# A change to a kernel

A Trainium2 kernel in Tile. Each change is traced through the code before it is run; then its result is given, and at the end why.

## The inputs

From the reference program:

~~~python
D_MODEL = 1024
BATCH = 1
SEQ = 512
DEPTH = 2
GRID_W = 64
CTX_LEN = 256
N_MOD = 9
FFN_HIDDEN = 2816
NORM_EPS = 1e-6
ROPE_THETA = 10000.0
Q_BLOCK = 128
DIFF_HEADS = 4
DIFF_HD = 64
MLA_HEADS = 4
MLA_Q_RANK = 256
MLA_KV_RANK = 128
MLA_NOPE = 128
MLA_ROPE = 64
MLA_V = 128
MLA_SCALE = (MLA_NOPE + MLA_ROPE) ** -0.5
SSD_HEADS = 16
SSD_HD = 64
SSD_INNER = SSD_HEADS * SSD_HD
SSD_GROUPS = 4
SSD_STATE = 128
SSD_CONV = 5
SSD_CHUNK = 128
NA_HEADS = 8
NA_HD = 64
NA_WIN_R = 8
NA_WIN_C = 16
DIFF_W = DIFF_HEADS * 2 * DIFF_HD
MLA_OUT = MLA_HEADS * MLA_V
AB_SIZES = (DIFF_W, DIFF_W, DIFF_W, MLA_Q_RANK, MLA_KV_RANK, MLA_ROPE)
IN_AB = DIFF_W * 3 + MLA_Q_RANK + MLA_KV_RANK + MLA_ROPE
MIX_AB = DIFF_W + MLA_OUT
SSD_CONV_CH = SSD_INNER + 2 * SSD_GROUPS * SSD_STATE
NA_W = NA_HEADS * NA_HD
CD_SIZES = (SSD_INNER, SSD_CONV_CH, 2 * SSD_HEADS, NA_W, NA_W, NA_W)
IN_CD = SSD_INNER + SSD_CONV_CH + 2 * SSD_HEADS + 3 * NA_W
MIX_CD = SSD_INNER + NA_W
~~~

The reference program's inputs, by name, type and shape:

~~~text
x: float32 [1, 512, 1024]
c: float32 [1, 1024]
ctx: float32 [1, 256, 1024]
c_ctx: float32 [1024]
w_mod: float32 [2, 1024, 9216]
b_mod: float32 [2, 9216]
g_ffn1: float32 [2, 1024]
w_ffn1_in: float32 [2, 1024, 5632]
w_ffn1_out: float32 [2, 2816, 1024]
g_mix: float32 [2, 1024]
g_ffn2: float32 [2, 1024]
w_ffn2_in: float32 [2, 1024, 5632]
w_ffn2_out: float32 [2, 2816, 1024]
ab_w_in: float32 [1, 1024, 1984]
ab_lam_q1: float32 [1, 64]
ab_lam_k1: float32 [1, 64]
ab_lam_q2: float32 [1, 64]
ab_lam_k2: float32 [1, 64]
ab_g_subln: float32 [1, 128]
ab_g_q: float32 [1, 256]
ab_w_uq: float32 [1, 256, 768]
ab_g_kv: float32 [1, 128]
ab_w_ukv: float32 [1, 128, 1024]
ab_w_out: float32 [1, 1024, 1024]
cd_w_in: float32 [1, 1024, 4640]
cd_conv_w: float32 [1, 5, 2048]
cd_conv_b: float32 [1, 2048]
cd_dt_bias: float32 [1, 2, 16]
cd_a_log: float32 [1, 2, 16]
cd_d_skip: float32 [1, 2, 16]
cd_g_norm: float32 [1, 1024]
cd_rpb: float32 [1, 8, 15, 31]
cd_w_out: float32 [1, 1536, 1024]
g_final: float32 [1024]
~~~

## The kernel

This version passes the check below. Parts that the changes do not touch are left out, as marked.

~~~python
import math
from contextlib import ExitStack, nullcontext
import numpy as np
import concourse.bass as bass
import concourse.tile as tile
from concourse import mybir
F32 = mybir.dt.float32
F32R = mybir.dt.float32r
BF16 = mybir.dt.bfloat16
AF = mybir.ActivationFunctionType
ALU = mybir.AluOpType
AX = mybir.AxisListType
P = 128
D = 1024
KD = D // P
NX = 512
NC = 256
T = NX + NC
FF = 2816
NFT = FF // P
EPS = 1e-6
GRID_W = 64
SLOT = 774
NU = 39
STREAMS = ((0, 0, NX), (1, NX, NC))
FINE = ((0, 0, 256), (0, 256, 256), (1, NX, NC))
def fine(streams):
    return FINE if len(streams) == 2 else FINE[:2]
class Acc:
    def __init__(self, parts):
        self.parts = parts
    def at(self, m, c0, n):
        for (p0, ap) in self.parts:
            if p0 <= c0 and c0 + n <= p0 + ap.shape[-1]:
                return ap[:m, c0 - p0:c0 - p0 + n]
        raise AssertionError
    def pieces(self, total):
        out = []
        for (p0, ap) in self.parts:
            n = min(ap.shape[-1], total - p0)
            if n > 0:
                out.append((p0, n, ap[:, :n]))
        return out
MLA_SCALE = 192.0 ** -0.5
LAMBDA_INIT = 0.8 - 0.6 * math.exp(0.0)
ROT = [(i + 16) % 32 for i in range(32)]
CONST_COLS = 128 + 256 + 2 + 2
class Hybrid:
    def __init__(self, es, tc, a):
        self.tc, self.nc, self.a = tc, tc.nc, a
        pool = lambda n, b, **k: es.enter_context(tc.tile_pool(name=n, bufs=b, **k))
# ... lines 52 to 65 left out
    def u(self, n=T, dt=F32, name="u"):
        t = self.pu.tile([P, SLOT], dt, tag="u", name=name)
        return t[:, :n]
    def sm(self, n, name, bufs=None, dt=F32):
        k = {} if bufs is None else {"bufs": bufs}
        return self.psm.tile([P, n], dt, tag=f"sm_{name}", name=name, **k)
    def ps(self, name="ps"):
        return self.pps.tile([P, 1024], F32, tag="ps", name=name)
    def pb(self, name="pb"):
        return self.ppb.tile([P, 512], F32, tag="pb", name=name)
    def wraw(self, src):
        n = src.shape[-1]
        r = self.pwr.tile([P, 1024], F32, tag="wr", name="wraw")[:, :n]
        if self.held:
            self.held -= 1
            with self.tc.issue_after(self.gate.ins):
                self.nc.sync.dma_start(r, src)
        else:
            self.nc.sync.dma_start(r, src)
        return r
    def wload(self, src, pool=False):
        nc = self.nc
        n = src.shape[-1]
        r = self.wraw(src)
        H = self.pwh.tile([P, 1024], F32R, tag="wH", name="wH")[:, :n]
        L = self.pwh.tile([P, 1024], F32R, tag="wL", name="wL")[:, :n]
        nc.scalar.copy(H, r)
        (nc.gpsimd if pool else nc.vector).tensor_tensor(L, r, H.bitcast(F32), ALU.subtract)
        return H, L
    def wfeed(self, srcs):
        self.wsrcs.extend(srcs)
    def wahead(self, n):
        while len(self.wq) < n and self.wsrcs:
            self.wq.append(self.wload(self.wsrcs.pop(0)))
    def wtake(self, n):
        self.wahead(n)
        out, self.wq = self.wq[:n], self.wq[n:]
        return out
    def mm3(self, out, l, r, start, stop):
        mm = self.nc.tensor.matmul
        mm(out, l[0], r[0], start=start, stop=False)
        mm(out, l[0], r[1], start=False, stop=False)
        mm(out, l[1], r[0], start=False, stop=stop)
    def acc2(self, name):
        return Acc([(0, self.ps(name))])
    def acc2b(self, name):
        return Acc([(0, self.pb(name)), (NX, self.pb(name))])
    def accs(self, n, name):
        return [self.acc2(name) if i < 2 else self.acc2b(name) for i in range(n)]
    def proj_k(self, blocks, streams, rhs, nk, ready):
        for k in range(nk):
            next(ready)
            for acc, (WH, WL), w0, wk, m in blocks:
                lo = w0 + wk * k
                for (s, c0, n) in streams:
                    self.mm3(acc.at(m, c0, n), (WH[:, lo:lo + m], WL[:, lo:lo + m]),
                             (rhs[0][k][:, c0:c0 + n], rhs[1][k][:, c0:c0 + n]), k == 0, k == nk - 1)
    def proj(self, blocks, streams, rhs, nk, ks=None):
        for (s, c0, n) in streams:
            for k in ks or range(nk):
                for acc, (WH, WL), w0, wk, m in blocks:
                    lo = w0 + wk * k
                    self.mm3(acc.at(m, c0, n), (WH[:, lo:lo + m], WL[:, lo:lo + m]),
                             (rhs[0][k][:, c0:c0 + n], rhs[1][k][:, c0:c0 + n]), k == 0, k == nk - 1)
    def split(self, src, H, L, pool=False):
        nc = self.nc
        nc.scalar.copy(H, src)
        (nc.gpsimd if pool else nc.vector).tensor_tensor(L, src, H.bitcast(F32), ALU.subtract)
    def stacked(self, f, n, key, name):
        nc = self.nc
        S = [self.u(n, F32R, name + "S") for _ in range(2)]
        L = self.u(n, F32R, name + "L")
        for e in range(2):
            r, o = slice(64 * e, 64 * e + 64), slice(64 - 64 * e, 128 - 64 * e)
            nc.scalar.copy(S[e][r], f[r])
            nc.vector.tensor_tensor(L[r], f[r], S[e][r].bitcast(F32), ALU.subtract)
            nc.gpsimd.dma_start(S[e][o], (S[e] if key else L)[r])
        return S, L
    def score2(self, outs, q, k, qs, chunks):
        mm = self.nc.tensor.matmul
        for c0, ks in chunks:
            n = ks.stop - ks.start
            for e, out in outs:
                mm(out[:, c0:c0 + n], q[0][e][:, qs], k[0][e][:, ks], start=True, stop=False)
            for e, out in outs:
                r = slice(64 * e, 64 * e + 64)
                mm(out[:, c0:c0 + n], q[0][e][r, qs], k[1][r, ks], start=False, stop=True)
    def evac_split(self, src, H, L, scale=None):
        nc = self.nc
        if scale is None:
            nc.scalar.copy(H, src)
            nc.vector.tensor_tensor(L, src, H.bitcast(F32), ALU.subtract)
        else:
            nc.scalar.activation(H, src, AF.Identity, scale=scale)
            nc.vector.scalar_tensor_tensor(L, src, scale, H.bitcast(F32), ALU.mult, ALU.subtract)
    def tick(self, n):
        self.due += n
        while self.due >= 1 and self.bg:
            self.due -= 1
            self.bg.pop(0)()
        self.due = min(self.due, 1.0)
    def spawn(self, gen):
        if next(gen, self) is not self:
            self.active.append(gen)
    def step(self):
        stages = list(reversed(self.active))
        for g in stages:
            if next(g, self) is self:
                self.active.remove(g)
            self.fill_some(self.share / len(stages))
    def pipeline(self, items):
        for it in items:
            if callable(it):
                it()
            else:
                if it is not None:
                    self.active.append(it)
                self.step()
        while self.active:
            self.step()
    def fill_until(self, cond):
        while not cond():
            self.credit -= next(self.filler, 0.0)
# ... lines 189 to 201 left out
    def load(self):
        nc, a = self.nc, self.a
        c = self.pc
        self.cst = c.tile([P, CONST_COLS], F32, name="cst")
# ... lines 206 to 210 left out
        self.x = c.tile([P, KD, T], F32, name="x")
        self.bmod = c.tile([P, 2, 9, KD], F32, name="bmod")
        nc.scalar.dma_start(self.bmod, a["bmod"])
        self.gcol = c.tile([P, 7, KD], F32, name="gcol")
        nc.scalar.dma_start(self.gcol, a["gcol"])
        self.neghalf = c.tile([P, 8], F32, name="neghalf")
        nc.gpsimd.memset(self.neghalf, -0.5)
        self.mod = [c.tile([P, 9, KD, 2], F32, name=f"mod{l}") for l in range(2)]
        self.gsc = c.tile([P, 6, KD, 2], F32, name="gsc")
        self.half = c.tile([P, 4, KD, 2], F32, name="half")
    def load_small(self):
        nc, a, c = self.nc, self.a, self.pc
        self.absmall = c.tile([P, 8], F32, name="absmall")
        nc.scalar.dma_start(self.absmall, a["absmall"])
        self.convw = c.tile([P, 16, 6], F32, name="convw")
        nc.scalar.dma_start(self.convw, a["convw"])
        self.rows = c.tile([P, 3, 32], F32, name="rows")
        nc.scalar.dma_start(self.rows, a["cdrows"].unsqueeze(0).to_broadcast((P, 3, 32)))
    def load_x(self):
        for k in range(KD):
            self.nc.sync.dma_start(self.x[:, k], self.a["xT"][:, k])
    def silu_c(self):
        nc, a = self.nc, self.a
        cc = self.sm(KD * 2, "ccol", 1)
        nc.scalar.dma_start(cc, a["ccol"])
        self.sc = self.pc.tile([P, KD, 32], F32, name="sc")
        nc.gpsimd.memset(self.sc, 0.0)
        nc.scalar.activation(self.sc[:, :, 0:2], cc.rearrange("p (k s) -> p k s", s=2), AF.Silu)
    def silu_rows(self):
        nc, a = self.nc, self.a
        self.cb = []
        for s in range(2):
            row = []
            for h in range(2):
                t = self.u(512, name="cb")
                nc.scalar.dma_start(t, a["crow"][s:s + 1, h * 512:(h + 1) * 512].to_broadcast((P, 512)))
                nc.scalar.activation(t, t, AF.Silu)
                row.append(t)
            self.cb.append(row)
    def mod_load(self, dt):
        self.wmod[dt] = []
        for k0, nk in ((0, 3), (3, 3), (6, 2)):
            r = self.u(nk * 256, name="wmod")
            self.gate = self.nc.sync.dma_start(r, self.a["wmodA"][dt][:, k0 * 256:(k0 + nk) * 256])
            self.wmod[dt].append((k0, nk, r))
    def mod_first(self, dt):
        nc = self.nc
        acc = self.pb("modacc")
# ... lines 259 to 271 left out
    def gscale(self, l, which, dt=None):
        sl = slice(0, KD) if dt is None else slice(dt, dt + 1)
        n = sl.stop - sl.start
        gi = which * 2 + l
        ns = 1 if l == 1 and which == 2 else 2
        self.nc.vector.scalar_tensor_tensor(
            self.gsc[:, gi, sl, :ns], self.mod[l][:, 3 * which + 1, sl, :ns], 1.0,
            self.gcol[:, gi, sl].unsqueeze(2).to_broadcast([P, n, ns]), ALU.add, ALU.mult)
    def half_scale(self, l, which):
        i = l * 2 + which
        ns = 1 if l == 1 and which == 1 else 2
        self.nc.vector.tensor_scalar(self.half[:, i, :, :ns], self.mod[l][:, 2 + 6 * which, :, :ns], 0.5, None, ALU.mult)
# ... lines 284 to 287 left out
        acc = self.sm(4, "modp", 4)
# ... lines 289 to 296 left out
    def queue_mods(self, l, js):
        self.silu_rows()
        both = lambda j: l == 0 or j < 5
        for j in js:
            for dt in range(KD):
                self.bg.append(lambda l=l, j=j, dt=dt: self.mod_block(l, j, dt, (0, 1) if both(j) else (0,)))
            if j % 3 == 1:
                self.bg.append(lambda l=l, j=j: self.gscale(l, j // 3))
            elif j in (2, 8):
                self.bg.append(lambda l=l, j=j: self.half_scale(l, j // 6))
# ... lines 307 to 321 left out
    def spread(self, r, n):
        bc = self.pb("bc") if n <= 512 else self.ps("bc")
        for t in range(n // P):
            self.nc.tensor.transpose(bc[:, t * P:(t + 1) * P], r[:, t:t + 1].to_broadcast([P, P]), self.ident)
        return bc[:, :n]
    def norm_begin(self, apart):
        self.acc = self.u(T, name="acc")
        self.sql = self.u(T, name="sql") if apart else None
    def norm_add(self, k, c0, n):
        nc = self.nc
        x, sl = self.x[:, k, c0:c0 + n], slice(c0, c0 + n)
        if k == 0:
            nc.scalar.activation(self.acc[:, sl], x, AF.Square)
        elif k == KD - 1 and self.sql is not None:
            nc.scalar.activation(self.sql[:, sl], x, AF.Square)
        else:
            sq = self.u(n, name="sq")
            nc.scalar.activation(sq, x, AF.Square)
            nc.vector.tensor_tensor(self.acc[:, sl], self.acc[:, sl], sq, ALU.add)
    def norm_next(self, l, which, streams):
        self.nrm = (l, which, fine(streams))
        self.hH = self.hL = None
        self.stats = {}
    def norm_stat(self, ci):
        s, c0, n = self.nrm[2][ci]
        self.stats[ci] = self.rstd((self.acc,) if self.sql is None else (self.acc, self.sql), c0, n, D, EPS)
    def norm_apply(self, ci):
# ... lines 349 to 363 left out
        def scaled(k):
            ts[k] = self.u(n, name="nt")
            nc.vector.scalar_tensor_tensor(ts[k], self.x[:, k, c0:c0 + n], self.gsc[:, gidx, k, s:s + 1], bc, ALU.mult, ALU.mult)
        for k in range(2):
            scaled(k)
        for k in range(KD):
            t, shift = ts.pop(k), self.mod[l][:, shift_j, k, s:s + 1]
            H, L = self.hH[k][:, c0:c0 + n], self.hL[k][:, c0:c0 + n]
# ... lines 372 to 388 left out
    def norm_first(self):
# ... lines 390 to 394 left out
        def scaled(k):
            t = self.u(T, name="nt")
            for (s, c0, n) in STREAMS:
                self.mark = nc.vector.scalar_tensor_tensor(t[:, c0:c0 + n], self.x[:, k, c0:c0 + n], self.gsc[:, 0, k, s:s + 1],
                                                           bc[:, c0:c0 + n], ALU.mult, ALU.mult)
            return t
        def ready():
# ... lines 402 to 405 left out
            for k in range(KD):
# ... lines 407 to 415 left out
                for (s, c0, n) in STREAMS:
                    H = self.hH[k][:, c0:c0 + n]
# ... lines 418 to 421 left out
    def resid(self, acc, d, ch, scal, norm):
        s, c0, n = ch
        xs = self.x[:, d, c0:c0 + n]
        self.nc.vector.scalar_tensor_tensor(xs, acc.at(P, c0, n), scal[:, d, s:s + 1], xs, ALU.mult, ALU.add)
        if norm and n == 256 and d >= KD - 3:
            self.norm_add(d, c0, n)
# ... lines 428 to 459 left out
    def ffn_feed(self, l, which):
        win, wout = self.a[f"win{l}{which}"], self.a[f"wout{l}{which}"]
        f0 = 0
        for nf in (8, 7, 7):
            self.wfeed([win[2 * f0 + j] for j in range(2 * nf)])
            self.wfeed([wout[d][:, f0 * P:(f0 + nf) * P] for d in range(KD)])
            f0 += nf
    def ffn(self, l, which, streams, rate, norm, feed, ready=None):
# ... lines 468 to 471 left out
        for gi, nf in enumerate((8, 7, 7)):
# ... lines 473 to 476 left out
            while i < len(order):
                head = gi == 0 and i == 0
                take = order[i:i + (3 if head else 1)]
                i += len(take)
                if head and ready is not None:
                    next(ready)
                accs = self.accs(len(take), "pgu")
                with self.tc.issue_after(self.mark.ins) if head and ready is not None else nullcontext():
                    blocks = [(acc, w, 0, P, P) for acc, w in zip(accs, self.wtake(len(take)))]
                if not head:
                    self.wahead(1)
                if head and ready is not None:
                    self.proj_k(blocks, streams, (self.hH, self.hL), KD, ready)
                    self.held = 6
# ... lines 491 to 494 left out
                if head:
                    self.wahead(1)
                    if ready is not None:
                        self.queue_mods(0, range(2, 9))
                for acc, (f, half) in zip(accs, take):
                    if half == 0:
                        s = pend[f] = self.u(n, name="sg")
                        for (c0, w, ap) in acc.pieces(n):
                            nc.scalar.activation(s[:, c0:c0 + w], ap, AF.Silu)
                    else:
                        g = pend.pop(f)
                        for (c0, w, ap) in acc.pieces(n):
                            nc.vector.tensor_tensor(g[:, c0:c0 + w], g[:, c0:c0 + w], ap, ALU.mult)
                        H, L = self.u(n, F32R, "gH"), self.u(n, F32R, "gL")
                        self.split(g, H, L, pool=True)
                        gH.append(H)
                        gL.append(L)
                    self.tick(self.rate)
            if gi == 2:
                feed()
            self.out_proj(nf, (gH, gL), streams, self.half[:, 2 * l + which], norm if gi == 2 else None)
            f0 += nf
    def rope(self, acc, dst, scale):
        nc = self.nc
        for (c0, n, ap) in acc.pieces(T):
            nc.scalar.activation(dst[:, c0:c0 + n], ap, AF.Copy, scale=scale)
        rot = self.u(NX, name="rot")
        nc.vector.stream_shuffle(rot, dst[:, :NX], mask=ROT)
        nc.vector.tensor_tensor(rot, rot, self.rsin, ALU.mult)
        nc.vector.tensor_tensor(dst[:, :NX], dst[:, :NX], self.rcos, ALU.mult)
        nc.vector.tensor_tensor(dst[:, :NX], dst[:, :NX], rot, ALU.add)
    def rope_split(self, src, scale, name, put):
        f = self.u(T, name="ropef")
        self.rope(src, f, scale)
        yield
        put(self.stacked(f, T, name == "k", name))
    def softmax_parts(self, ps, cols):
        nc = self.nc
        nm = self.sm(1, "nm")
        nc.vector.tensor_reduce(nm, ps[:, :cols], op=ALU.max, axis=AX.X, negate=True)
        p = self.u(cols, name="p")
        s = self.sm(1, "psum")
        nc.scalar.activation(p, ps[:, :cols], AF.Exp, bias=nm, scale=1.0, accum_out=s)
        r = self.sm(1, "rsum")
        nc.vector.reciprocal(r, s)
        return p, r, s
    def transposes(self, src, n, out):
        for t in range(n):
            self.nc.tensor.transpose(out[:, t * P:(t + 1) * P], src[:, t * P:(t + 1) * P], self.ident)
    def head_values(self, vp, t, out):
        nc = self.nc
        for hd in range(4):
            src = vp[:, hd * P:(hd + 1) * P]
            if (hd + t) % 2:
                nc.vector.tensor_copy(out[hd][:, t], src)
            else:
                nc.scalar.copy(out[hd][:, t], src)
    def key_chunks(self, qt):
        return ((0, NX), (NX, NC)) if qt < 4 else ((NX, NC),)
    def mixer_ab(self):
        nc, a = self.nc, self.a
        h = (self.hH, self.hL)
        rt = self.u(NX, name="rcos")
        nc.sync.dma_start(rt, a["rope"][:, 0])
        self.rcos = rt
        rt = self.u(NX, name="rsin")
        nc.sync.dma_start(rt, a["rope"][:, 1])
        self.rsin = rt
        small = self.absmall
# ... lines 564 to 572 left out
        nlam = self.pc.tile([P, 1], F32, name="nlam")
        nc.vector.scalar_tensor_tensor(nlam, le[:, 1:2], LAMBDA_INIT, le[:, 0:1], ALU.subtract, ALU.subtract)
        def block(i):
            w = self.wtake(1)[0]
            self.wahead(1)
            p = self.acc2("pq")
            self.proj([(p, w, 0, P, P)], STREAMS, h, KD)
            return p
        qk = {}
        def head_block(hd, which, acc=None):
            put = lambda v: qk.__setitem__((hd, which), v)
            acc = block(2 * hd + which) if acc is None else acc
            yield from self.rope_split(acc, 1.0 if which else 0.125, "qk"[which], put)
        cat = [None] * 8
        nc.vector.tensor_scalar(small[:, 4:5], small[:, 0:1], 1.0 - LAMBDA_INIT, None, ALU.mult)
        def to_cat(o, gcol, idx):
            H, L = self.u(T, F32R, "catH"), self.u(T, F32R, "catL")
            for (_, c0, n) in STREAMS:
                pt = self.pb("pt")
                self.transposes(o[:, c0:c0 + n], n // P, pt)
                self.evac_split(pt[:, :n], H[:, c0:c0 + n], L[:, c0:c0 + n], gcol)
            cat[idx] = (H, L)
        def turned(p, n):
            at = self.u(n * P, name="at")
            for t0 in range(0, n, 4):
                m = min(4, n - t0)
                pt = self.pb("pt")
                self.transposes(p[:, t0 * P:], m, pt)
                nc.scalar.copy(at[:, t0 * P:(t0 + m) * P], pt[:, :m * P])
            return at
        def pv(at, kts, v, hd):
            po = self.pb("po")
            for i, kt in enumerate(kts):
                nc.tensor.matmul(po[:, :P], at[:, i * P:(i + 1) * P], v[hd][:, kt],
                                 start=i == 0, stop=i == len(kts) - 1)
            return po[:, :P]
        ods, sss = {}, {}
        def diff(hd, qt):
# ... lines 611 to 615 left out
            kts = range(6) if qt < 4 else range(4, 6)
            n = len(kts)
            off = kts[0] * P
            qs = slice(qt * P, (qt + 1) * P)
# ... lines 620 to 645 left out
        def mla(hd, qt):
# ... lines 647 to 651 left out
            kts = range(6) if qt < 4 else range(4, 6)
            n = len(kts)
            off = kts[0] * P
            qs = slice(qt * P, (qt + 1) * P)
# ... lines 656 to 668 left out
            if qt == 5:
                yield
                to_cat(o, None, 4 + hd)
        half_w = lambda half: lambda d: a["wabo"][d][:, half * 512:(half + 1) * 512]
        half_rhs = lambda half: ([c[0] for c in cat[4 * half:4 * half + 4]], [c[1] for c in cat[4 * half:4 * half + 4]])
        self.wfeed([a["wabqk"][3]] + [a["wabv"][i] for i in range(4)] + [a["wabqk"][i] for i in range(4, 12)]
                   + [a["wuq"][0], a["wukv"], a["wuq"][1]])
        accs = self.accs(3, "pq")
        self.head([(acc, w, 0, P, P) for acc, w in zip(accs, self.wtake(3))])
        items = [head_block(i // 2, i % 2, acc) for i, acc in enumerate(accs)] + [head_block(1, 1)]
        vd = [self.u(T, name="vh").rearrange("p (t e) -> p t e", e=P) for _ in range(4)]
        def values():
# ... lines 681 to 694 left out
            yield
        items.append(values())
        items.append(lambda: self.start_fill(self.ab_fill(h, qk, small, lat)))
        for hd in range(4):
            items.append(lambda s=(2.5, 3.0, 3.0, 4.0)[hd]: self.set_share(s))
            items.append(lambda hd=hd: self.fill_until(lambda: (hd, 1) in qk))
            for qt in range(6):
                items.append(diff(hd, qt))
        items.append(lambda: self.set_share(0.8))
        for hd in range(4):
            items.append(lambda hd=hd: self.fill_until(lambda: len(lat.get("kn", ())) > hd))
            for qt in range(6):
                items.append(mla(hd, qt))
        items.append(lambda: self.fill_some(1000.0))
        self.pipeline(items)
        self.wfeed([half_w(i)(d) for i in range(2) for d in range(KD)])
        self.ffn_feed(0, 1)
        self.out_proj(4, half_rhs(0), STREAMS, self.mod[0][:, 5], None)
        self.out_proj(4, half_rhs(1), STREAMS, self.mod[0][:, 5], (0, 2, STREAMS))
    def start_fill(self, gen):
        self.filler, self.credit = gen, 0.0
    def set_share(self, s):
        self.share = s
    def quanta(self, blocks, streams, rhs, nk, quantum):
        done = 0.0
        for (_, c0, n) in streams:
            for k in range(nk):
                for acc, (WH, WL), w0, wk, m in blocks:
                    lo = w0 + wk * k
                    self.mm3(acc.at(m, c0, n), (WH[:, lo:lo + m], WL[:, lo:lo + m]),
                             (rhs[0][k][:, c0:c0 + n], rhs[1][k][:, c0:c0 + n]), k == 0, k == nk - 1)
                    done += 3 * n / 2400.0
                if done >= quantum:
                    yield done
                    done = 0.0
        if done:
            yield done
    def pieces(self, w, w0, wk, nk, rhs, quantum, evac):
        for (_, c0, n) in STREAMS:
            acc = self.pb("pf")
            done = 0.0
            for k in range(nk):
# ... lines 737 to 739 left out
                done += 3 * n / 2400.0
                if done >= quantum and k < nk - 1:
                    yield done
                    done = 0.0
            evac(c0, n, acc[:, :n])
            yield done
    def rope_x(self, dst):
        nc = self.nc
        rot = self.u(NX, name="rot")
        nc.vector.stream_shuffle(rot, dst[:, :NX], mask=ROT)
        nc.vector.tensor_tensor(rot, rot, self.rsin, ALU.mult)
        nc.vector.tensor_tensor(dst[:, :NX], dst[:, :NX], self.rcos, ALU.mult)
        nc.vector.tensor_tensor(dst[:, :NX], dst[:, :NX], rot, ALU.add)
    def ab_fill(self, h, qk, small, lat):
        nc = self.nc
        def take():
            w = self.wtake(1)[0]
            self.wahead(1)
            return w
        def projected(w, w0, nk, rhs, scale, rope, put, name):
            f = self.u(T, name="pf")
            def evac(c0, n, ap):
                nc.scalar.activation(f[:, c0:c0 + n], ap, AF.Copy, scale=scale)
                if rope and c0 == 0:
                    self.rope_x(f)
            yield from self.pieces(w, w0, P, nk, rhs, 1.2, evac)
            if name is None:
                put(f)
                return
            if name == "kr":
                H, L = self.u(T, F32R, name + "H"), self.u(T, F32R, name + "L")
                self.split(f, H, L)
                put((H, L))
            else:
                put(self.stacked(f, T, name == "k", name))
        for hd in (2, 3):
            for wh in range(2):
                yield from projected(take(), 0, KD, h, 1.0 if wh else 0.125, True,
                                     lambda v, key=(hd, wh): qk.__setitem__(key, v), "qk"[wh])
        raw = []
        for i in range(2):
            yield from projected(take(), 0, KD, h, 1.0, False, raw.append, None)
        def squares(fs):
            acc = self.u(T, name="lacc")
            nc.scalar.activation(acc, fs[0], AF.Square)
            for f in fs[1:]:
                sq = self.u(T, name="lsq")
                nc.scalar.activation(sq, f, AF.Square)
                nc.vector.tensor_tensor(acc, acc, sq, ALU.add)
            return acc
        def scaled(r, fs, gs):
            for (_, c0, n) in STREAMS:
                bc = self.spread(r[:, c0 // P:(c0 + n) // P], n)
                for f, g in zip(fs, gs):
                    nc.vector.scalar_tensor_tensor(f[:, c0:c0 + n], f[:, c0:c0 + n], g, bc, ALU.mult, ALU.mult)
        def parts(fs, key):
            lat[key] = ([], [])
            for f in fs:
                H, L = self.u(T, F32R, "latH"), self.u(T, F32R, "latL")
                self.split(f, H, L)
                lat[key][0].append(H)
                lat[key][1].append(L)
        acc = squares(raw[:2])
        yield from projected(take(), 0, KD, h, 1.0, False, raw.append, None)
        rq = self.rstd((acc,), 0, T, 256, EPS)
        acc = squares(raw[2:])
        kr = projected(take(), 0, KD, h, 1.0, True, lambda v: lat.__setitem__("kr", v), "kr")
        for i in range(2):
            yield next(kr)
# ... lines 809 to 814 left out
        scaled(rk, raw[2:], (small[:, 3:4],))
        yield from kr
        parts(raw[2:], "ckv")
        def evac_to(H, L, scale):
            return lambda c0, n, ap: self.evac_split(ap, H[:, c0:c0 + n], L[:, c0:c0 + n], scale)
        lat.update(qn=[], kn=[], qr=[], v=[self.u(T, name="vh").rearrange("p (t e) -> p t e", e=P) for _ in range(4)])
        wq, wkv, ckv = take(), take(), lat["ckv"]
        for t in range(6):
            vp = self.pb("pvm")
# ... lines 824 to 827 left out
        def query(b):
            H, L = self.u(T, F32R, "qnH"), self.u(T, F32R, "qnL")
            yield from self.pieces(wq, b * 256, P, 2, lat["cq"], 1.2, evac_to(H, L, MLA_SCALE))
            lat["qn"].append((H, L))
        for hd in range(4):
            if hd == 2:
                wq = take()
            yield from query(2 * (hd % 2))
            if hd % 2 == 0:
                yield from projected(wq, 256, 2, lat["cq"], MLA_SCALE, True, lat["qr"].append, "qr")
            H, L = self.u(T, F32R, "knH"), self.u(T, F32R, "knL")
            yield from self.pieces(wkv, hd * P, P, 1, ckv, 1.2, evac_to(H, L, None))
            lat["kn"].append((H, L))
    def mixer_cd(self):
# ... lines 842 to 845 left out
        dsum = self.pc.tile([P, 16], F32, name="dsum")
        nc.vector.tensor_tensor(dsum, rows[:, 2, 0:16], rows[:, 2, 16:32], ALU.add)
        yspill = self.pd.tile([KD, P, NX], F32, name="yspill")
        vspill = self.pd.tile([T, 512], F32, name="vspill")
        csd = self.pd.tile([4, 2, 16, P], F32, name="csd")
# ... lines 851 to 868 left out
        def tcol(t):
            return t * P if t < 4 else 514 + (t - 4) * P
        def tok_transposes(y, name):
            o = self.u(T, name=name)
            for t0, n in ((0, 4), (4, 2)):
                pt = self.pb("ptt")
                for t in range(n):
                    nc.tensor.transpose(pt[:, t * P:(t + 1) * P], y[:, tcol(t0 + t):tcol(t0 + t) + P], self.ident)
                nc.scalar.copy(o[:, t0 * P:(t0 + n) * P], pt[:, :n * P])
            return o
        grp = [{"x": [None, None]} for _ in range(4)]
        def take():
            w = self.wtake(1)[0]
            self.wahead(1)
            return w
        def xbc_done(g, kind, p):
            y = yield from conv(p, {"b": 8 + g, "x0": 2 * g, "x1": 2 * g + 1, "c": 12 + g}[kind], NX if kind == "c" else T, kind)
            if kind == "c":
                grp[g]["cT"] = y
                return
            yield
            o = tok_transposes(y, "tok")
            if kind == "b":
                grp[g]["bT"], grp[g]["b"] = y, o
            else:
                grp[g]["x"][int(kind[1])] = o
        def xbc(g, kind):
            p = self.acc2("pxbc")
            yield from self.quanta([(p, take(), 0, P, P)], STREAMS[:1] if kind == "c" else STREAMS, h, KD, 1.2)
            self.spawn(xbc_done(g, kind, p))
        def xbc_first(kinds):
            accs = self.accs(3, "pxbc")
            self.head([(acc, w, 0, P, P) for acc, w in zip(accs, self.wtake(3))])
            return [xbc_done(0, kind, acc) for kind, acc in zip(kinds, accs)]
        def gate(g):
            pz = self.ps("pz")
            for hf in range(2):
                w = take()
                for kk in range(4):
                    k = hf * 4 + kk
                    for t in range(4):
                        self.mm3(pz[:, t * 256:(t + 1) * 256],
                                 (h[0][k][:, t * P:(t + 1) * P], h[1][k][:, t * P:(t + 1) * P]),
                                 (w[0][:, kk * 256:(kk + 1) * 256], w[1][:, kk * 256:(kk + 1) * 256]),
                                 k == 0 and t % 2 == 0, k == KD - 1 and t % 2 == 1)
                    yield 1.3
            grp[g]["z"] = [self.u(512, name="z") for _ in range(2)]
# ... lines 916 to 922 left out
        tt = self.pc.tile([P, 192], F32, name="dtv")
        dtt = self.pc.tile([P, 192], F32, name="dtt")
        cs = self.pc.tile([P, 2, 6, 16], F32, name="cs")
        ecs = self.pc.tile([P, 2, 6, 16], F32, name="ecs")
        etot = self.pc.tile([P, 2, 6, 16], F32, name="etot")
        wst = self.pc.tile([P, 2, 6, 16], F32, name="wst")
        ldt = self.pc.tile([P, 192], F32, name="ldt")
        ldd = ldt.rearrange("p (t d c) -> p d t c", d=2, c=16)
        dtd = dtt.rearrange("p (t d c) -> p d t c", d=2, c=16)
        def dt_proj():
            p = self.acc2("pdt")
            yield from self.quanta([(p, take(), 0, 32, 32)], STREAMS, h, KD, 1.2)
            self.spawn(steps(p))
        def steps(p):
# ... lines 937 to 962 left out
            ea = self.u(32, name="ea")
            nc.sync.dma_start(ea, a["cdrows"][1:2].to_broadcast((P, 32)))
            nc.scalar.activation(ea, ea, AF.Exp)
            adt = self.u(192, name="adt")
# ... lines 967 to 990 left out
            for dr in range(2):
                nc.vector.tensor_copy(csT[32 * dr:32 * dr + 16], pct[32 * dr:32 * dr + 16, :])
                nc.sync.dma_start(csd[:, dr].rearrange("t h l -> h t l"),
                                  csT[32 * dr:32 * dr + 16].rearrange("h (t l) -> h t l", l=P))
        xcols = [self.x[:, k, NX:T] for k in range(KD)]
# ... lines 996 to 998 left out
        def states(g):
# ... lines 1000 to 1012 left out
            for i in range(5):
                for dr in range(2):
# ... lines 1015 to 1019 left out
                    if i == 0:
                        S = self.u(256, name="S")
                        nc.scalar.copy(S, pst[:, :256])
                    else:
                        S = xcols[4 * dr + ((i - 1) if dr == 0 else (4 - i))]
# ... lines 1025 to 1030 left out
        def chunk(g, t):
# ... lines 1032 to 1038 left out
            E = self.pe.tile([P, 1024], F32, tag="E", name="E")
            E4 = E.rearrange("p (d h l) -> p d h l", d=2, h=4)
            nc.sync.dma_start(E4, csd[t, :, hs(g), :].unsqueeze(0).to_broadcast((P, 2, 4, P)))
            yd = self.u(T, name="yd")
            for b in range(2):
# ... lines 1044 to 1061 left out
                nc.tensor.matmul(po[:, dr * 256:(dr + 1) * 256], cT[:, ts], xcols[4 * dr + t], start=True, stop=True)
            for hh in range(4):
                nc.tensor.matmul(py[:, hh * 64:(hh + 1) * 64], E4[:, 0, hh], xx[hh // 2][:, t, hh % 2],
                                 start=True, stop=True)
            nc.vector.tensor_tensor(yd[:, :512].rearrange("p (d h q) -> p d h q", d=2, h=4),
                                    po.rearrange("p (d h q) -> p d h q", d=2, h=4),
                                    ecs[:, :, t, hs(g)].unsqueeze(3).to_broadcast([P, 2, 4, 64]), ALU.mult)
            y = ytiles[t // 2][:, (t % 2) * 256:(t % 2) * 256 + 256]
            nc.vector.tensor_tensor(yd[:, 512:768], yd[:, 512:768], yd[:, 256:512], ALU.add)
            nc.vector.tensor_tensor(y, py[:, 0:256], yd[:, 0:256], ALU.add)
            nc.vector.tensor_tensor(y, y, yd[:, 512:768], ALU.add)
            nc.vector.tensor_tensor(y, y, grp[g]["z"][t // 2][:, (t % 2) * 256:(t % 2) * 256 + 256], ALU.mult)
            nc.scalar.activation(yd[:, 0:256], y, AF.Square, accum_out=ss[:, t:t + 1])
            if t < 3:
                return
            yield
            v = self.sm(8, "v")[:, :4]
            nc.vector.tensor_scalar(v, ss, 1.0 / 1024, EPS, ALU.mult, ALU.add)
            r = self.sm(8, "r")[:, :4]
            nc.gpsimd.tensor_tensor(r, v, self.neghalf[:, :4], ALU.pow)
            yield
            for i in range(4):
                y = ytiles[i // 2][:, (i % 2) * 256:(i % 2) * 256 + 256]
                nc.vector.scalar_tensor_tensor(y, y, r[:, i:i + 1], gn, ALU.mult, ALU.mult)
            yield
            for b in range(2):
                pt = self.pb("pyt")
                for i in range(4):
                    nc.tensor.transpose(pt[:, i * P:(i + 1) * P],
                                        ytiles[i // 2][:, (i % 2) * 256 + b * P:(i % 2) * 256 + (b + 1) * P], self.ident)
                o = self.u(512, name="yT")
                nc.scalar.copy(o, pt)
                nc.sync.dma_start(yspill[2 * g + b], o)
        vgrid = vspill[0:NX].rearrange("(c r) d -> c r d", r=8)
        nqk, nsp, vpc, orow, oT = {}, {}, {}, {}, [None] * 4
        def na_v(half):
            px = self.ps("pvx")
            pc = self.pb("pvc")
            for hf in range(2):
                w = take()
                for kk in range(4):
                    k = hf * 4 + kk
                    for t in range(6):
                        out = px[:, t * 256:(t + 1) * 256] if t < 4 else pc[:, (t - 4) * 256:(t - 3) * 256]
                        self.mm3(out, (h[0][k][:, t * P:(t + 1) * P], h[1][k][:, t * P:(t + 1) * P]),
                                 (w[0][:, kk * 256:(kk + 1) * 256], w[1][:, kk * 256:(kk + 1) * 256]),
                                 k == 0 and t % 2 == 0, k == KD - 1 and t % 2 == 1)
                    yield 1.92
            cols = slice(half * 256, half * 256 + 256)
            for j in range(3):
                v = self.u(512, name="vn")
                if j % 2:
                    nc.vector.tensor_copy(v, px[:, 512:1024])
                else:
                    nc.scalar.copy(v, pc if j else px[:, 0:512])
                v3 = v.rearrange("p (t d) -> p t d", t=2)
                if j == 2:
                    nc.sync.dma_start(vspill[NX:T, cols].rearrange("(t p) d -> p t d", p=P), v3)
                    continue
                for rr in range(2):
                    nc.sync.dma_start(vgrid[:, 4 * j + rr:4 * j + rr + 3:2, cols], v3[64 * rr:64 * rr + 64])
        def na_load(half):
            for r0, cbs in ((0, (0, 2, 4)), (64, (1, 3, 5)), (384, (6, 8, 9))):
                v = self.u(T, name="vt")
                src = vspill[r0:r0 + 3 * P, half * 256:(half + 1) * 256].rearrange("(t p) d -> p t d", p=P)
                nc.sync.dma_start(v.rearrange("p (t d) -> p t d", t=3), src)
                for i, cb in enumerate(cbs):
                    vpc[(half, cb)] = v[:, i * 256:(i + 1) * 256]
            yield
        def na_proj(i):
            n = T if i % 2 else NX
            acc = self.acc2("pn")
            yield from self.quanta([(acc, take(), 0, P, P)], STREAMS if n > NX else STREAMS[:1], h, KD, 1.2)
            p = acc.parts[0][1]
            f = self.u(n, name="nf")
            to, frm = ("p (c w r) -> p c w r", "p (r c w) -> p c w r") if i % 2 else ("p (c r w) -> p c r w", "p (r c w) -> p c r w")
            nc.scalar.activation(f[:, 0:NX].rearrange(to, c=8, w=8), p[:, 0:NX].rearrange(frm, r=8, w=8), AF.Copy,
                                 scale=1.0 if i % 2 else 0.125)
            if n > NX:
                nc.scalar.copy(f[:, NX:T], p[:, NX:T])
            nqk[i] = f
        def na_split(i):
            nsp[i] = self.stacked(nqk.pop(i), T if i % 2 else NX, i % 2, "n")
            if i % 2:
                hp = i // 2
                nsp[("b", hp)] = [self.u(T, name="rpb") for _ in range(2)]
                for e_ in range(2):
                    nc.sync.dma_start(nsp[("b", hp)][e_], a["rpb"][2 * hp + e_])
            yield
        vkeys = ((0, 2), (1, 3), (3, 5), (4, 6))
        kstart = (0, 64, 192, 256)
        pat = (0, 1, 1, 2)
        def na_unit(hp, gq):
            q, k, bias = nsp[2 * hp], nsp[2 * hp + 1], nsp[("b", hp)]
            sc = self.ps("nsc")
            sc2 = sc.rearrange("p (e k) -> p e k", e=2)
            qs = slice(gq * P, (gq + 1) * P)
            self.score2([(e_, sc2[:, e_]) for e_ in range(2)], q, k, qs, ((0, slice(kstart[gq], kstart[gq] + 256)), (256, slice(NX, T))))
            for e_ in range(2):
                nc.vector.tensor_tensor(sc2[:, e_, 0:256], sc2[:, e_, 0:256], bias[e_][:, pat[gq] * 256:pat[gq] * 256 + 256], ALU.add)
            nm = self.sm(2, "nnm", 4)
            nc.vector.tensor_reduce(nm, sc2, op=ALU.max, axis=AX.X, negate=True)
            s = self.sm(2, "nsum", 4)
            ps = []
            for e_ in range(2):
                p = self.u(512, name="np")
                nc.scalar.activation(p, sc2[:, e_], AF.Exp, bias=nm[:, e_:e_ + 1], scale=1.0, accum_out=s[:, e_:e_ + 1])
                ps.append(p)
            r = self.sm(2, "nrs", 4)
            nc.vector.reciprocal(r, s)
            yield
            ats = []
            for e_ in range(2):
                pt = self.pb("npt")
                self.transposes(ps[e_], 4, pt)
                at = self.u(512, name="nat")
                if e_:
                    nc.vector.tensor_copy(at, pt)
                else:
                    nc.scalar.copy(at, pt)
                ats.append(at)
            yield
            if gq == 0:
                orow[hp] = self.u(512, name="no")
            po = self.pb("npo")
            vk = [vpc[(hp // 2, cb)] for cb in vkeys[gq] + (8, 9)]
            for e_ in range(2):
                nc.tensor.matmul(po[64 * e_:64 * e_ + 64, P:2 * P], r[:, e_:e_ + 1].to_broadcast([P, 64]), self.ident,
                                 start=True, stop=True, tile_position=(0, 64 * e_))
            for i in range(4):
                for e_ in range(2):
                    c0 = (hp % 2) * P + e_ * 64
                    nc.tensor.matmul(po[64 * e_:64 * e_ + 64, :P], vk[i][:, c0:c0 + 64], ats[e_][:, i * P:(i + 1) * P],
                                     start=i == 0, stop=i == 3, tile_position=(0, 64 * e_))
            o = orow[hp]
            nc.scalar.copy(o[:, qs], po[:, P:2 * P])
            nc.vector.tensor_tensor(o[:, qs], po[:, :P], o[:, qs], ALU.mult)
            if gq < 3:
                return
            yield
            H, L = self.u(NX, F32R, "oH"), self.u(NX, F32R, "oL")
            pp = orow[hp].rearrange("p (c r w) -> p r c w", r=8, w=8)
            nat = lambda ap: ap.rearrange("p (r c w) -> p r c w", r=8, w=8)
            nc.scalar.copy(nat(H), pp)
            nc.vector.tensor_tensor(nat(L), pp, nat(H).bitcast(F32), ALU.subtract)
            oT[hp] = (H, L)
        def project_out():
            for half in range(2):
                ys = []
                for b in range(4 * half, 4 * half + 4):
                    f = self.u(NX, name="yld")
                    nc.sync.dma_start(f, yspill[b])
                    H, L = self.u(NX, F32R, "yH"), self.u(NX, F32R, "yL")
                    self.split(f, H, L)
                    ys.append((H, L))
                yield 0.0
                for d in range(KD):
                    acc = Acc([(0, self.pb("po"))])
                    yield from self.quanta([(acc, take(), 0, P, P)], STREAMS[:1], hl(ys), 4, 1.2)
                    self.resid(acc, d, STREAMS[0], self.mod[1][:, 5], False)
        hl = lambda v: ([c[0] for c in v], [c[1] for c in v])
        kinds = ("b", "x0", "x1", "c")
        order = [("dt",), ("c", 0), ("z", 0), ("v", 0)]
        for g in range(1, 4):
            order += [(kind, g) for kind in kinds] + [("z", g)] + ([("v", 1)] if g == 1 else [])
        order += [("n", i) for i in range(8)]
        for o in order:
            kind, g = o[0], o[-1]
            if kind == "dt":
                self.wfeed([a["wdt"]])
            elif kind == "z":
                self.wfeed([a["wz"][g, hf] for hf in range(2)])
            elif kind == "v":
                self.wfeed([a["wnv"][g, hf] for hf in range(2)])
            elif kind == "n":
                self.wfeed([a["wnqk"][g]])
            else:
                self.wfeed([a["wxbc"][{"b": 8 + g, "x0": 2 * g, "x1": 2 * g + 1, "c": 12 + g}[kind]]])
        self.wfeed([a["wcdo1"][d][:, half * 512:(half + 1) * 512] for half in range(2) for d in range(KD)])
        self.wfeed([a["wcdo2"][d] for d in range(KD)])
        self.ffn_feed(1, 1)
        reached, allowed = [], []
        def projections():
            for o in order:
                kind, g = o[0], o[-1]
                while kind == "b" and g not in allowed:
                    yield -1.0
                gen = {"dt": dt_proj, "z": lambda: gate(g), "v": lambda: na_v(g), "n": lambda: na_proj(g)}.get(kind, lambda: xbc(g, kind))
                yield from gen()
                reached.append(o)
            yield from project_out()
        def upto(o):
            return lambda: self.fill_until(lambda: o in reached)
        items = [lambda: self.set_share(6.0)] + xbc_first(("b", "x0", "x1"))
        items.insert(1, lambda: self.start_fill(projections()))
        items += [None] * 5
        budget = (7.7, 5.5, 7.3, 6.0)
        for g in range(4):
            items += [upto(("z", g)), None, None, lambda g=g: self.set_share(budget[g]), states(g), lambda g=g: allowed.append(g + 1)]
            for t in range(4):
                items.append(chunk(g, t))
                if (g, t) == (3, 1):
                    items.append(na_load(0))
                if (g, t) == (3, 2):
                    items += [upto(("n", 1)), na_split(0), na_split(1)]
        items.append(lambda: self.set_share(2.0))
        for hp in range(4):
            for gq in range(4):
                items.append(na_unit(hp, gq))
                if hp < 3 and gq in (1, 2):
                    items += [upto(("n", 2 * hp + 1 + gq)), na_split(2 * hp + 1 + gq)]
                if hp == 1 and gq == 0:
                    items.append(na_load(1))
        items.append(lambda: self.fill_some(1000.0))
        self.pipeline(items)
        self.out_proj(4, hl(oT), STREAMS[:1], self.mod[1][:, 5], (1, 2, STREAMS[:1]))
    def run(self, out):
        a = self.a
        self.out = out
        self.load()
        self.silu_c()
        self.load_x()
        self.load_small()
        for dt in range(3):
            self.mod_load(dt)
        self.norm_begin(True)
        for k in range(KD):
            self.norm_add(k, 0, T)
        ready = self.norm_first()
        self.ffn_feed(0, 0)
        self.ffn(0, 0, STREAMS, 1.0, (0, 1, STREAMS), lambda: self.wfeed([a["wabqk"][i] for i in range(3)]), ready)
        self.mixer_ab()
        self.queue_mods(1, range(0, 5))
        self.ffn(0, 1, STREAMS, 0.7, (1, 0, STREAMS), lambda: self.ffn_feed(1, 0))
        self.queue_mods(1, range(5, 9))
        self.ffn(1, 0, STREAMS, 0.6, (1, 1, STREAMS), lambda: self.wfeed([a["wxbc"][i] for i in (8, 0, 1)]))
        self.mixer_cd()
        self.ffn(1, 1, STREAMS[:1], 0, (None, None, STREAMS[:1]), lambda: None)
        self.norm_apply(1)
def _consts():
    c = np.zeros((P, CONST_COLS), np.float32)
    c[:, 0:128] = np.eye(P)
    i = np.arange(P)
    c[:, 128:256] = i[:, None] <= i[None, :]
    c[:, 256:384] = i[:, None] >= i[None, :]
    for g in range(4):
        for s in range(2):
            c[32 * g + s, 384 + s] = 1.0
    c[:, 386:388] = 1.0
    return c
def _rope():
    t = np.arange(NX)
    row = (t // GRID_W).astype(np.float32)
    col = (t % GRID_W).astype(np.float32)
    nf = 16
    freqs = (np.float32(10000.0) ** (-np.arange(nf, dtype=np.float32) / np.float32(nf))).astype(np.float32)
    ar, ac = row[:, None] * freqs, col[:, None] * freqs
    ang = np.concatenate([ar, ar, ac, ac], axis=-1).astype(np.float32)
    cos, sin = np.cos(ang), np.sin(ang)
    sign = np.where((np.arange(64) % 32) < 16, -1.0, 1.0).astype(np.float32)
    tab = np.stack([cos.T, (sin * sign).T], axis=1)
    return np.ascontiguousarray(np.concatenate([tab, tab], axis=0).astype(np.float32))
# ... lines 1324 to 1340 left out
def _layout(i):
    f = lambda v: np.ascontiguousarray(v)
    i = {k: np.asarray(v) for k, v in i.items()}
    o = {}
    xa = np.concatenate([i["x"][0], i["ctx"][0]], 0)
# ... lines 1346 to 1397 left out
def hybrid_kernel(tc, args, out):
    with ExitStack() as es:
        Hybrid(es, tc, args).run(out)
def kernel(**inputs):
    import concourse.bacc as _bacc
    from concourse.bass_utils import run_bass_kernel_spmd as _run
    arrays = _layout(inputs)
    nc = _bacc.Bacc("TRN2", target_bir_lowering=False, num_devices=1)
    args, feed = {}, {}
    for name, v in arrays.items():
        feed[f"in_{name}"] = v
        args[name] = nc.dram_tensor(f"in_{name}", v.shape, mybir.dt.from_np(v.dtype), kind="ExternalInput").ap()
    out = nc.dram_tensor("out_y", (P, KD, NX), F32, kind="ExternalOutput").ap()
# ... lines 1411 to 1416 left out
~~~

## The check

Each version is built for the chip and then run in the instruction-level simulator with its race detector on. The run must end, and the outputs must be finite and agree with the reference within bounds. A version can fail by a data race, a semaphore race, a deadlock, NaN or inf, wrong values, a read of memory that it has not written, or a refusal by the build. The simulator fills memory that was never written with NaN and refuses most reads of bytes that still belong to an earlier tile. Tile gives a tile its slot at its first write; tiles of one tag take their slots in the order in which the code first writes them, while other ready work may be reordered; a deadlock over slots is found when the kernel is built.

## Change 1, to the kernel above

~~~diff
--- before.py
+++ after.py
@@ -1206,18 +1206,22 @@
             nc.vector.tensor_tensor(nat(L), pp, nat(H).bitcast(F32), ALU.subtract)
             oT[hp] = (H, L)
         def project_out():
+            ys = [None] * 8
+            def fetch(b):
+                f = self.u(NX, name="yld")
+                nc.sync.dma_start(f, yspill[b])
+                H, L = self.u(NX, F32R, "yH"), self.u(NX, F32R, "yL")
+                self.split(f, H, L)
+                ys[b] = (H, L)
+            for b in range(4):
+                fetch(b)
+            yield 0.0
             for half in range(2):
-                ys = []
-                for b in range(4 * half, 4 * half + 4):
-                    f = self.u(NX, name="yld")
-                    nc.sync.dma_start(f, yspill[b])
-                    H, L = self.u(NX, F32R, "yH"), self.u(NX, F32R, "yL")
-                    self.split(f, H, L)
-                    ys.append((H, L))
-                yield 0.0
                 for d in range(KD):
+                    if not half and d >= 1:
+                        fetch(4 + d - 1) if d < 1 + 4 else None
                     acc = Acc([(0, self.pb("po"))])
-                    yield from self.quanta([(acc, take(), 0, P, P)], STREAMS[:1], hl(ys), 4, 1.2)
+                    yield from self.quanta([(acc, take(), 0, P, P)], STREAMS[:1], hl(ys[4 * half:4 * half + 4]), 4, 1.2)
                     self.resid(acc, d, STREAMS[0], self.mod[1][:, 5], False)
         hl = lambda v: ([c[0] for c in v], [c[1] for c in v])
         kinds = ("b", "x0", "x1", "c")
@@ -1264,7 +1268,7 @@
                     items.append(na_load(0))
                 if (g, t) == (3, 2):
                     items += [upto(("n", 1)), na_split(0), na_split(1)]
-        items.append(lambda: self.set_share(2.0))
+        items.append(lambda: self.set_share(1.5))
         for hp in range(4):
             for gq in range(4):
                 items.append(na_unit(hp, gq))
~~~

### Trace

1. The diff, hunk by hunk.
- Hunk 1, `project_out`: the four-line load and split of `yspill[b]` becomes `fetch(b)`. Blocks 0..3 are fetched at the start, blocks 4..7 during half 0 at d = 1..4. The second `yield 0.0` is gone. It touches DRAM tile `yspill`, tag "u" (yld, yH, yL), tag "pb" (po), the weight queue through `take()`, and the list `ys`.
- Hunk 2: `set_share(2.0)` becomes `set_share(1.5)` before the `na_unit` items. It alters how much of the filler `projections()` is traced per pipeline step.

2. Indices of `fetch`. The condition is `not half and d >= 1`, then `fetch(4 + d - 1) if d < 1 + 4`. Half 0: d=0 none; d=1 fetch(4); d=2 fetch(5); d=3 fetch(6); d=4 fetch(7); d=5..7 none. Half 1: none. `yspill` has shape `[KD, P, NX]`, so b = 0..7 is in range. Half 0 reads `ys[0:4]`, filled before `yield 0.0`. Half 1 reads `ys[4:8]`, filled by d=4 of half 0. No `None` reaches `hl`, and the name `hl` is bound before the generator first runs.

3. Weight order. `wfeed` queues `wcdo1[d][:, half*512:(half+1)*512]` for half, then d: 16 entries. The new loop calls `take()` once per (half, d) in the same order, and `fetch` takes no weight. Each block is contracted with nk=4 against `ys[4*half:4*half+4]`, the blocks it met before. The `start` and `stop` flags in `quanta` are `k == 0` and `k == 3`, unchanged.

4. Operands. `nc.sync.dma_start(f, yspill[b])` is DRAM to SBUF, fp32 to fp32, with no cast. `split` has ScalarE write H, and VectorE reads f and H and writes L, all SBUF tiles from partition 0. On the sync queue the loads now stand between `wraw` loads of half 0. On ScalarE and VectorE the splits stand between `wload` splits and `resid`. All of these work on pool tiles whose dependencies Tile tracks in traced order, so what remains is the traced order itself.

5. Who writes `yspill[4..7]`, and is the write traced before the moved read? The writer is the last stage of `chunk(g, 3)`: `nc.sync.dma_start(yspill[2 * g + b], o)`. Blocks 4, 5 come from `chunk(2, 3)` and blocks 6, 7 from `chunk(3, 3)`. A read traced ahead of that write would fetch unwritten DRAM. `project_out` starts only after ("n", 7) is in `reached`.

6. Position of the writes. `chunk(3, 3)` has three printed yields after `if t < 3: return`, plus any in lines 1032-1061, which are left out. Call its own step S0. The following steps are S1 `na_unit(0,0)`, S2 `na_unit(0,1)`, S3 `na_split(2)`, S4 `na_unit(0,2)`, S5 `na_split(3)`. With only the printed yields the write of blocks 6, 7 is traced in S3. Each hidden yield adds one step. `chunk(2, 3)` lies more than six steps earlier: two `None`, `states(3)`, the chunks of group 3, `na_load(0)` and two splits.

7. Position of the reads. `upto(("n", 1))` forces the filler to n1 shortly before S0. A projection `na_proj(i)` yields `3 * n / 2400` per k over 8 k: 5.12 for even i (512 columns), 7.68 for odd i (768 columns). From n2 to n7 that is 3 × 5.12 + 3 × 7.68 = 38.4. One d of half 0 costs 4 × 0.64 = 2.56, so `fetch(6)` at d=3 stands 7.68 further, 46.08 after n1, and `fetch(4)` stands at 40.96.

8. How fast can the filler cover 46.08? `step` hands out `share / len(stages)` per stage, one share per step. After `upto(("n", 1))` come three steps at share 6.0 (`na_split(0)`, `na_split(1)`, S0): 18. S1 and S2 give 1.5 each: 21. `upto(("n", 2))` asks for 5.12, already passed. S3 brings 22.5, S4 24, S5 25.5. `fill_until` subtracts what it traces from `credit`, so forcing does not add to the budget. `fill_some` is left out. If the filler was already past n1 at that `upto`, the counts shift by that lead, which the printed lines do not give. On the printed numbers the gap at S3 is 23.6, and closing it takes about 16 more steps at 1.5. The write of blocks 6, 7 is traced well before `fetch(6)`.

9. The effect of hunk 2 on that order. The old code read blocks 4..7 at 38.4 + 8 × 2.56 = 58.9 with share 2.0. The new code reads block 6 at 46.08 with share 1.5. The read moves 12.8 earlier in filler cost, and the lower share delays the filler by 0.5 per step from S1 on. The margin of step 8 already includes both.

10. Does the lower share starve a consumer? `na_split(i)` pops `nqk[i]` and each call is preceded by `upto(("n", i))`, but for `na_split(0)`, which stands behind `upto(("n", 1))`. For hp=0 that is n2 and n3, for hp=2 n6 and n7. `reached.append(o)` runs after `nqk[i] = f`. `na_load(1)` needs `na_v(1)`, which precedes ("b", 2) in `order` and is passed by `upto(("z", 2))`. The rest of the filler is drained by `fill_some(1000.0)` before `out_proj` takes `wcdo2`.

11. Slots of tag "u", `NU = 39`. Before the change half 0 held 8 tiles (yH, yL × 4). Now the count climbs from 8 to 16 by d=4, plus one yld for the length of a split. Could a first write wait on a slot whose release lies behind it? That needs more than 39 tiles live at one traced point.

12. Timing of that peak. From S1 there are 16 units, 6 splits and one load, 23 steps: about 34.5 of credit at 1.5. With the 18 from before, the filler reaches about 52.5 after n1 by the last unit. `fetch(7)` stands at 38.4 + 10.24 = 48.64, which is 30.6 past S0, near step 21, that is `na_unit(3,1)`. n7 is forced before step 18.

13. Live tiles near `na_unit(3,1)`. ys: 16. `oT[0..2]`: 6. `vpc` of half 1: 3, those of half 0 having been last read by hp=1. `nsp[6]`, `nsp[7]`: each S pair 2, the key L 1, the query L freed after its DMA, 5 in all. rpb: 2. `orow[3]`: 1. np and nat in flight: one unit per stage, 2 + 2 + 2 = 6 at most. yld: 1. The sum is 40 if every transient peaks together. `step` runs the reversed list, newest first, so a new unit's np (2) is written while the previous unit's np (2) and the older unit's nat (2) are live, and then nat (2) is added before np is released: up to 8 briefly.

14. That sum needs correcting against the lines. The previous unit's np tile e is released once its transposes finish, and its nat e is written from PSUM after them, so np turns into nat one for one and the in-flight count stays 6. yld lives only until L is written: at `fetch(7)` yld, H and L bring ys to 17 for that split alone. The filler runs between stages, after the newest stage at the earliest, so 40 is reachable only if `fetch(7)` lands before the oldest unit's stage in a step with three units in flight and `oT[2]` already written. Otherwise the count is 36 to 38. The hH and hL tiles were last read by n7; their allocation is left out, as are `fill_some` and the pool's `bufs`. The exact landing step cannot be formed from the printed lines.

15. Weighing. Indices, weights, operands and the `yspill` order close on printed lines. The riskiest new access is `fetch(6)`, ordered behind `nc.sync.dma_start(yspill[2 * g + b], o)` by the margin of step 8. The one open place is the "u" count, 36 to 40 against 39, where only one narrow placement exceeds the pool and could be a slot deadlock at build. No fault is certain, so the version should pass, with a deadlock over "u" slots as the possible failure.

Verdict before the run: it passes the check (chance of passing: 62 in 100).

### Result

The version produced NaN or inf.

~~~text
NonfiniteError: yspill_18491 has 65536 nan elements, 100%
~~~

## Trying a fix

The message counts 65536 NaN elements, 128 x 512, one whole `yspill` block: a `fetch` was traced before the block's writing DMA. Steps 7 and 8 measure from n1, but the filler has passed n1. Group 3 costs 38.56; four chunks at 7.3 pay 29.2 before `upto(("z", 3))`. The next seven steps pay 44.6 and three more 18, so the filler stands near 53.2 after z3 at S0. `fetch(6)` needs only 51.2 + 7.68 = 58.88, near S4 at 1.5. `chunk(3, 3)` writes blocks 6 and 7 at S3, likely later through left-out yields. The line at fault is `fetch(4 + d - 1)`. Blocks 6 and 7 must be read at half 1, as before; blocks 4 and 5 come from `chunk(2, 3)` and may go early. Loading those unsplit also spares "u" slots.

~~~diff
--- before.py
+++ after.py
@@ -1207,20 +1207,22 @@
             oT[hp] = (H, L)
         def project_out():
-            ys = [None] * 8
+            early = {}
             def fetch(b):
                 f = self.u(NX, name="yld")
                 nc.sync.dma_start(f, yspill[b])
-                H, L = self.u(NX, F32R, "yH"), self.u(NX, F32R, "yL")
-                self.split(f, H, L)
-                ys[b] = (H, L)
-            for b in range(4):
-                fetch(b)
-            yield 0.0
+                return f
             for half in range(2):
+                ys = []
+                for b in range(4 * half, 4 * half + 4):
+                    f = early.pop(b) if b in early else fetch(b)
+                    H, L = self.u(NX, F32R, "yH"), self.u(NX, F32R, "yL")
+                    self.split(f, H, L)
+                    ys.append((H, L))
+                yield 0.0
                 for d in range(KD):
-                    if not half and d >= 1:
-                        fetch(4 + d - 1) if d < 1 + 4 else None
+                    if not half and d >= 6:
+                        early[d - 2] = fetch(d - 2)
                     acc = Acc([(0, self.pb("po"))])
-                    yield from self.quanta([(acc, take(), 0, P, P)], STREAMS[:1], hl(ys[4 * half:4 * half + 4]), 4, 1.2)
+                    yield from self.quanta([(acc, take(), 0, P, P)], STREAMS[:1], hl(ys), 4, 1.2)
                     self.resid(acc, d, STREAMS[0], self.mod[1][:, 5], False)
         hl = lambda v: ([c[0] for c in v], [c[1] for c in v])
~~~

Blocks 4 and 5 are read after n7, long after `chunk(2, 3)` wrote them. Blocks 6 and 7 are read at 71.68, about S12 at 1.5, later in pipeline steps than in the passing version with 2.0. The risk is a deadlock over "u": two raw tiles join the 8 of half 0, and with both `vpc` halves and two `nsp` pairs live the sum near `na_split(5)` is about 38 of 39. Left-out credit handling could shift that. Chance of passing: 76 in 100.

The patched version passed the check.

The run confirms that both orders and the "u" slots hold in the patched version, which was not run on a chip. The position of 53.2 assumes zero carried credit, a guess at left-out lines. "Blocks 6 and 7 must be read at half 1" is false: any point traced after the write serves. The patch cures the read, but by distance: no flag ties it to the spill, the place still to mend. It gives up prefetching blocks 6 and 7 and the early splits.

## Why change 1 failed

Tile draws dependencies in traced order, and no line holds `project_out` back until the last spill. The original kernel read blocks 4..7 at cost 110.24, counted from the gate that admits group 3, with share 2.0: by estimate the tenth step after that of `chunk(3, 3)`. Only that distance protected it. A chip would be harmed too: the load has no write before it, so stale DRAM enters the projection.

The trace in hindsight. Step 5 asked the right question and step 8 closed it wrongly. Step 7 took `upto(("n", 1))` as the filler's position. Step 8 dismissed any lead as one "which the printed lines do not give".

The printed `budget`, `order` and item list allow an estimate. By the step of `chunk(3, 2)`, six steps at 7.3 and five at 6.0 give 73.8, against 38.56 + 12.8 = 51.36 to finish n1. That is a lead of about 22.4, so by this estimate the `upto` forces nothing.

The gap at S3 is then about 1.1, not 23.6, which is less than one step. The estimate alone still puts `fetch(6)` just behind the write. That a read came first is shown by the NaN, and yields of `chunk` or credit rules in the left-out lines can account for the difference. Steps 9 and 15 inherited the false margin. Step 12 placed `fetch(7)` near step 21, when by this estimate it lands near the sixth step, so steps 13 and 14 counted tiles at the wrong point. The slot deadlock did not occur: the failing version was built and ran as far as the NaN. The patched version, which holds fewer tiles early, did not deadlock either.

To carry over. When a read of a spilled DRAM tile moves earlier inside a credit-paced filler generator, or its write moves later, or the share rises, look for an explicit flag that ties it to the traced write. If there is none, count the filler's credit from its last blocking gate, because an `upto` sets only a lower bound on its position.
